# A change to a kernel

A Trainium2 kernel in Tile. Each change is traced through the code before it is run; then its result is given, and at the end why.

## The inputs

From the reference program:

~~~python
D_MODEL = 1024
BATCH = 1
SEQ = 2048
DEPTH = 1
CHUNK = 64
N_LEFT_CHUNKS = 8
HEAD_DIM = 64
D_ATT = 3 * D_MODEL // 8
D_RET = 3 * D_MODEL // 8
D_CONV = D_MODEL - D_ATT - D_RET
D_MIX = D_ATT + D_CONV + D_RET
H_ATT = D_ATT // HEAD_DIM
H_RET = D_RET // HEAD_DIM
CONV_K = 31
REL_CLIP = 128
D_FF = 4 * D_MODEL
D_PLE = 256
ROPE_THETA = 10000.0
EPS = 1e-6
SPLIT_SIZES = [D_ATT, D_ATT, D_ATT, 2 * D_CONV, D_RET, D_RET, D_RET, D_RET]
D_IN = sum(SPLIT_SIZES)
kernel_name = "hymba_style_chunk_causal_hybrid_trunk"
_first_inputs = setup_inputs
_narrow_inputs = setup_inputs
~~~

The reference program's inputs, by name, type and shape:

~~~text
x: float32 [1, 2048, 1024]
p: float32 [1, 1, 2048, 256]
norm_mix_g: float32 [1, 1024]
w_in: float32 [1, 1024, 3200]
qn_g: float32 [1, 64]
kn_g: float32 [1, 64]
rel_bias: float32 [1, 6, 257]
conv_w: float32 [1, 31, 256]
conv_b: float32 [1, 256]
conv_ln_g: float32 [1, 256]
conv_ln_b: float32 [1, 256]
conv_pw_w: float32 [1, 256, 256]
conv_pw_b: float32 [1, 256]
ret_gn_g: float32 [1, 384]
w_o: float32 [1, 1024, 1024]
norm_ffn_g: float32 [1, 1024]
w1: float32 [1, 1024, 4096]
w2: float32 [1, 4096, 1024]
norm_ple_g: float32 [1, 1024]
w_pg: float32 [1, 1024, 1024]
w_ple: float32 [1, 256, 1024]
~~~

## The kernel

This version passes the check below.

~~~python
import math
from contextlib import ExitStack
import numpy as np
import concourse.bass as bass
import concourse.tile as tile
from concourse import mybir
from concourse.masks import make_identity
from concourse._compat import with_exitstack
F32 = mybir.dt.float32
F32R = mybir.dt.float32r
AF = mybir.ActivationFunctionType
ALU = mybir.AluOpType
AX = mybir.AxisListType
P = 128
D = 1024
S = 2048
T = 512
NB = S // T
NT = T // P
KT = D // P
HD = 64
NH = 6
NPAIR = NH // 2
NTAP = 31
DC = 256
DFF = 4096
EPS = 1e-6
UNIT = 1024
HALF = 512
AHEAD = 2500
LATE = -1000
SQ = -150
AT, RT = (2, 4, 6), (3, 5, 7)
WOA = [(j, k) for ks in ((0, 1, 2, 3), (4, 5)) for j in range(2) for k in ks] + [(j, k) for j in range(2, KT) for k in range(6)]
@with_exitstack
def trunk(ctx, tc, a, out):
    nc = tc.nc
    V, A, G = nc.vector, nc.scalar, nc.gpsimd
    clk, posn = [0.0], [0.0]
    class PE:
        @staticmethod
        def matmul(o, x, y, start, stop):
            n = y.shape[-1]
            if y.dtype == F32R:
                clk[0] += max(n, 240) / 2200.0 * x.shape[0] / P
            else:
                clk[0] += max(4 * n * x.shape[-1] / P, 240) / 2200.0
            tc.keep_in_program_order(nc.tensor.matmul(o, x, y, start=start, stop=stop))
        @staticmethod
        def transpose(o, x, i):
            clk[0] += 240 / 2200.0
            tc.keep_in_program_order(nc.tensor.transpose(o, x, i))
    gp = ctx.enter_context(tc.tile_pool(name="gp", bufs=1))
    cpool = ctx.enter_context(tc.tile_pool(name="const", bufs=1))
    sp = ctx.enter_context(tc.tile_pool(name="sp", bufs=1))
    dram = ctx.enter_context(tc.tile_pool(name="dram", bufs=1, space=bass.MemoryType.DRAM))
    kept, seen = {}, {}
    ps = ctx.enter_context(tc.tile_pool(name="ps", bufs=1, space=bass.MemoryType.PSUM))
    def ctile(name, shape, src=None, dt=F32):
        t = cpool.tile(shape, dt, tag=name, name=name)
        if src is not None:
            nc.sync.dma_start(t, src)
        return t
    def stile(tag, bufs, shape, name=None, dt=F32):
        return sp.tile(list(shape), dt, tag=tag, name=name or tag, bufs=bufs)
    def rawt(name):
        return stile("raw", 2, [P, UNIT], name)
    def big(name, slot):
        return gp.tile([P, 8, T], F32R, tag=f"big{slot}", name=name, bufs=1)
    def anat(name):
        return stile("anat", 5, [P, 256], name)
    def rnat(name):
        return stile("rnat", 4, [P, 512], name)
    def etmp(name):
        return stile("et", 4, [P, 256], name)
    def tmp(name, n):
        return stile("t", 4, [P, n], name)
    def kv(name, shape=(P, 512), dt=F32):
        return stile("kv", 17, shape, name, dt)
    def cv(name, dt=F32, n=T):
        return stile("cv", 5, [P, n], name, dt)
    cnt = [0]
    def accb():
        return ps.tile([P, 512], F32, tag="acc", name="acc", bufs=2)
    def sb2(name):
        return ps.tile([P, 1024], F32, tag="s", name=name, bufs=2)
    def wide():
        cnt[0] += 1
        return accb() if cnt[0] % 4 < 2 else sb2("w")[:, :512]
    def rbank(name):
        return ps.tile([P, 512], F32, tag="r", name=name, bufs=1)
    def pob(name):
        return ps.tile([P, T], F32, tag="po", name=name, bufs=1)
    def f(t):
        return t.bitcast(F32)
    def wtile():
        return gp.tile([P, 2, 2, HALF], F32R, tag="w", name="w", bufs=6)
    def wsplit(w, x, n, eng):
        A.activation(w[:, 0, :n], x, AF.Copy)
        eng.tensor_tensor(w[:, 1, :n], x, f(w[:, 0, :n]), ALU.subtract)
    def wstage(key, u, n=HALF):
        d = kept[key] = dram.tile([P, 2, 2, n], F32, tag="k_" + key, name="k_" + key)
        nc.sync.dma_start(d, f(u)[:, :, :, :n])
    def wunit(name, i, n=HALF):
        key = name + "_".join(map(str, i))
        seen[key] = seen.get(key, 0) + 1
        with tc.high_priority(offset=AHEAD):
            u = wtile()
            if key in kept:
                nc.sync.dma_start(f(u)[:, :, :, :n], kept[key])
            else:
                raw = rawt("raw")
                nc.sync.dma_start(raw[:, : 2 * n], a[name][i])
                for c in range(2):
                    wsplit(u[:, c], raw[:, c * n : c * n + n], n, V)
        if key not in kept and seen[key] == (2 if name == "w2" else 1):
            wstage(key, u, n)
        return [u[:, 0], u[:, 1]]
    def wnat(name, p, n=HALF):
        ws = [w for i in range(4) for w in wunit(name, (p, i), n)]
        return lambda k: (ws[k][:, 0, :n], ws[k][:, 1, :n])
    def wstat(name, i):
        return blocks(wunit(name, (i,)))
    def blocks(ws):
        return lambda k: tuple(ws[k // 4][:, i, (k % 4) * P : (k % 4) * P + P] for i in range(2))
    def cost(n):
        return 3 * n / 2400.0
    def stream(name, *i):
        got = {}
        def blk(n):
            if n // 8 not in got:
                got.clear()
                got[n // 8] = wunit(name, (*i, n // 8))
            return tuple(got[n // 8][n % 8 // 4][:, s, (n % 4) * P : (n % 4) * P + P] for s in range(2))
        return blk
    def mm3s(o, x, y, start, stop):
        c = cost(o.shape[-1]) / 3
        PE.matmul(o, x[0], y[0], start=start, stop=False)
        yield c
        PE.matmul(o, x[0], y[1], start=False, stop=False)
        yield c
        PE.matmul(o, x[1], y[0], start=False, stop=stop)
    def gemm(items, nk, lag, lhs, rhs, n, evac):
        items = list(items)
        banks = {}
        for step in range((len(items) - 1) * lag + nk):
            for i, it in enumerate(items):
                k = step - i * lag
                if 0 <= k < nk:
                    if k == 0:
                        banks[i] = accb()
                    yield from mm3s(banks[i][:, :n], lhs(it, k), rhs(it, k), k == 0, k == nk - 1)
                    if k == nk - 1:
                        evac(it, banks.pop(i))
                    yield cost(n) / 3
    def tok(xh, xl, k0=0):
        return lambda t, k: (xh[:, k0 + k, t * P : t * P + P], xl[:, k0 + k, t * P : t * P + P])
    def rstd(o, var, n):
        G.tensor_tensor(o, var, nhalf[:, :n], ALU.pow)
    def split_tr(b, hi, lo, scale):
        A.activation(hi, b, AF.Copy, scale=scale)
        V.scalar_tensor_tensor(lo, b, scale, f(hi), ALU.mult, ALU.subtract)
    def stat_steps(w, nk, hi, lo, o, n):
        for k in range(nk):
            yield from mm3s(o, w(k), (hi(k), lo(k)), k == 0, k == nk - 1)
            yield cost(n) / 3
    def low_last(w, nk, hi, lo, o, n):
        c = cost(n) / 3
        for k in range(nk):
            for i in range(2):
                PE.matmul(o, w(k)[i], hi(k), start=(k + i == 0), stop=False)
                yield c
        for k in range(nk):
            PE.matmul(o, w(k)[0], lo(k), start=False, stop=(k == nk - 1))
            yield c
    def sumsq(halves, junk, ss, t):
        for j in range(2):
            A.activation(junk[j], halves[j], AF.Square, scale=1.0 / 32.0, accum_out=ss[:, 2 * t + j : 2 * t + j + 1])
    def meansq(ss, c=0, n=NT):
        v = ss[:, : 2 * NT].rearrange("p (t j) -> p t j", j=2)[:, c : c + n]
        o = ss[:, 2 * NT + c : 2 * NT + c + n]
        V.scalar_tensor_tensor(o, v[:, :, 1], EPS, v[:, :, 0], ALU.add, ALU.add)
        return o
    def rms_split(j, gidx, x, sq):
        h = cur["h"][j]
        g = ng[:, gidx, j : j + 1]
        A.activation(x[0][:, j], h, AF.Copy, scale=g)
        V.scalar_tensor_tensor(x[1][:, j], h, g, f(x[0][:, j]), ALU.mult, ALU.subtract)
        with tc.high_priority(offset=SQ):
            if j == 0:
                A.activation(sq, h, AF.Square)
            else:
                q = tmp("q", T)
                A.activation(q, h, AF.Square)
                V.tensor_tensor(sq, sq, q, ALU.add)
    def rms_rstd(r):
        b = rbank("ms")
        sq = cur["sq"]
        for t in range(NT):
            PE.matmul(b[:, t : t + 1], sq[:, t * P : t * P + P], ones, start=True, stop=True)
        v = stile("rms", 2, [P, 2 * NT])
        V.tensor_scalar(v[:, :NT], b[:, :NT], 1.0 / D, EPS, ALU.mult, ALU.add)
        rstd(v[:, NT:], v[:, :NT], NT)
        yield
        bcast(v[:, NT:], r)
        yield
    def bcast(v, r):
        b = rbank("rb")
        for t in range(NT):
            PE.transpose(b[:, t * P : t * P + P], v[:, t : t + 1].to_broadcast([P, P]), ident)
        A.activation(r, b[:, :T], AF.Copy)
    cur = {}
    W = dict(qk=5.0, st=4.5, ts=2.0, vo=1.6, r0=3.5, r1=2.4, r2=1.8, r3=11, c1=5.0, c2=4.0, c3=0.6)
    def xnorm(blk):
        xh, xl = big("xh", 0), big("xl", 1)
        cur["x"] = xh, xl
        tk = slice(blk * T, blk * T + T)
        ss = stile("xss", 1, [P, 44])
        def stats(t):
            x = [rnat("xs") for _ in range(2)]
            with tc.high_priority(offset=AHEAD):
                for j in range(2):
                    nc.sync.dma_start(x[j], a["x"][blk * T + t * P : blk * T + t * P + P, j * 512 : j * 512 + 512])
            sumsq(x, x, ss, t)
        for k in range(KT):
            raw = rnat("xraw") if blk else kv("xraw")
            with tc.high_priority(offset=AHEAD):
                nc.sync.dma_start(raw, a["xT"][k][:, tk])
            split_tr(raw, xh[:, k], xl[:, k], ng[:, 0, k : k + 1])
            if blk == 0:
                with tc.high_priority(offset=LATE):
                    q = tmp("q", T) if k else kv("sq0")
                    A.activation(q, raw, AF.Square)
                    if k:
                        V.tensor_tensor(sq, sq, q, ALU.add)
                    else:
                        sq = q
            yield
        r = ss[:, 12:16]
        if blk:
            for t in range(NT):
                stats(t)
                yield
            rstd(r, meansq(ss), NT)
        else:
            b = rbank("ms")
            for t in range(NT):
                PE.matmul(b[:, t : t + 1], sq[:, t * P : t * P + P], ones, start=True, stop=True)
            V.tensor_scalar(ss[:, 8:12], b[:, :NT], 1.0 / D, EPS, ALU.mult, ALU.add)
            rstd(r, ss[:, 8:12], NT)
        rk = ss[:, 16:40].rearrange("p (t n) -> p t n", n=NH)
        V.tensor_tensor(rk, kdec.unsqueeze(1).to_broadcast([P, NT, NH]),
                        r.unsqueeze(2).to_broadcast([P, NT, NH]), ALU.mult)
        rh = ss[:, 40:44]
        V.tensor_scalar(rh, r, 0.5, None, ALU.mult)
        cur["r"], cur["rk"], cur["rh"] = r, rk, rh
        yield
    def conv_proj(blk):
        xh, xl = cur["x"]
        hi, lo = (lambda k: xh[:, k]), (lambda k: xl[:, k])
        gls = []
        def sigmoid(b):
            sig = tmp("sig", T)
            V.tensor_tensor(sig, b, cur["R"], ALU.mult)
            A.activation(sig, sig, AF.Tanh, scale=0.5)
            V.scalar_tensor_tensor(sig, sig, 1.0, cur["R"], ALU.add, ALU.mult)
            return sig
        def glu(c, b, sig):
            gl = cv("gl", n=T + NTAP - 1)
            V.tensor_copy(gl[:, : NTAP - 1], hist[:, c])
            V.scalar_tensor_tensor(gl[:, NTAP - 1 :], b, 0.5, sig, ALU.mult, ALU.mult)
            V.tensor_copy(hist[:, c], gl[:, T:])
            gls.append(gl)
        if blk == 0:
            ss = [sb2("cvp") for _ in range(2)]
            bs = [s[:, i * 512 : i * 512 + 512] for s in ss for i in range(2)]
            for k in range(KT):
                u = cur["w"][k // 2][:, k % 2]
                for i in range(4):
                    w = tuple(u[:, x, i * P : i * P + P] for x in range(2))
                    yield from mm3s(bs[i], w, (hi(k), lo(k)), k == 0, k == KT - 1)
                    yield cost(T) / 3
        else:
            for c in range(2):
                if c == 0:
                    cur["R"] = cv("R")
                    bcast(cur["r"], cur["R"])
                b = accb()
                yield from stat_steps(wstat("wc", 2 * c), KT, hi, lo, b, T)
                sig = sigmoid(b)
                b = accb()
                yield from stat_steps(wstat("wc", 2 * c + 1), KT, hi, lo, b, T)
                glu(c, b, sig)
        def rest():
            if blk == 0:
                cur["R"] = cv("R")
                bcast(cur["r"], cur["R"])
                yield
                for c in range(2):
                    glu(c, bs[2 * c + 1], sigmoid(bs[2 * c]))
            ys = []
            with tc.high_priority(offset=LATE):
                for c in range(2):
                    gl = gls[c]
                    y = cv("y")
                    V.tensor_scalar(y, gl[:, :T], cw[:, c, 0:1], cvec[:, 0, c : c + 1], ALU.mult, ALU.add)
                    for j in range(1, NTAP):
                        V.scalar_tensor_tensor(y, gl[:, j : j + T], cw[:, c, j : j + 1], y, ALU.mult, ALU.add)
                    ys.append(y)
            cur["ys"] = ys
            yield
        if blk:
            for _ in rest():
                pass
        else:
            cur["rest"] = rest
    def load_pw():
        cur["pw"] = pww = ctile("pww", [P, 2, 2 * DC], dt=F32R)
        raw = tmp("pwraw", 512)
        nc.sync.dma_start(raw, a["pw"])
        A.activation(pww[:, 0], raw, AF.Copy)
        V.tensor_tensor(pww[:, 1], raw, f(pww[:, 0]), ALU.subtract)
        yield
    def consts():
        for t, n in ((gng, "ret_gn_g"), (geps, "geps"), (gstate, "gstate")):
            nc.sync.dma_start(t, a[n])
        yield
    def conv_mix():
        ys, pww = cur["ys"], cur["pw"]
        mh, ml = mix()
        z = [cv("z") for _ in range(2)]
        for u in range(2):
            b = rbank("cvt")
            b2 = b.rearrange("p (t n) -> p t n", n=DC)
            s6 = stile("s6", 2, [P, 20])
            for i in range(2):
                t = 2 * u + i
                for c in range(2):
                    PE.transpose(b2[:, i, c * P : c * P + P], ys[c][:, t * P : t * P + P], ident)
            for i in range(2):
                V.bn_stats(s6[:, 6 * i : 6 * i + 6], b2[:, i])
                V.bn_aggr(s6[:, 12 + 2 * i : 14 + 2 * i], s6[:, 6 * i : 6 * i + 6])
            mv = s6[:, 12:16].rearrange("p (t c) -> p t c", c=2)
            V.tensor_scalar(s6[:, 16:18], mv[:, :, 1], EPS, None, ALU.add)
            rstd(s6[:, 18:20], s6[:, 16:18], 2)
            for i in range(2):
                V.tensor_scalar(z[u][:, i * DC : i * DC + DC], b2[:, i], s6[:, 12 + 2 * i : 13 + 2 * i],
                                s6[:, 18 + i : 19 + i], ALU.subtract, ALU.mult)
            yield W["c1"], 5.0
        hl = []
        for c in range(2):
            b = rbank("cvb")
            for t in range(NT):
                PE.transpose(b[:, t * P : t * P + P], z[t // 2][:, (t % 2) * DC + c * P : (t % 2) * DC + c * P + P], ident)
            u = tmp("u", T)
            A.activation(ys[c], b, AF.Tanh, bias=cvh[:, 1, c : c + 1], scale=cvh[:, 0, c : c + 1])
            A.activation(u, b, AF.Identity, bias=cvh[:, 1, c : c + 1], scale=cvh[:, 0, c : c + 1])
            V.scalar_tensor_tensor(ys[c], ys[c], 1.0, u, ALU.add, ALU.mult)
            yh, yl = cv("yh", F32R), cv("yl", F32R)
            A.activation(yh, ys[c], AF.Copy)
            V.tensor_tensor(yl, ys[c], f(yh), ALU.subtract)
            hl.append((yh, yl))
            yield W["c2"], 3.0
        yield W["c3"]
        for c in range(2):
            b = rbank("cpw")
            w = lambda k: tuple(pww[:, i, k * DC + c * P : k * DC + c * P + P] for i in range(2))
            for k in range(2):
                for _ in mm3s(b, w(k), hl[k], k == 0, k == 1):
                    pass
            bias = cvec[:, 3, c : c + 1]
            A.activation(mh[:, c], b, AF.Identity, bias=bias)
            V.scalar_tensor_tensor(ml[:, c], b, bias, f(mh[:, c]), ALU.add, ALU.subtract)
            yield W["c2"]
    def att_proj(p):
        xh, xl = cur["x"]
        r = cur["r"]
        nats = [None] * NT
        v = kv("v", (P, NT, P))
        cur["an", p], cur["v", p] = nats, v
        def evac(t, b):
            n = anat("an")
            raw, sq = etmp("qk"), etmp("sq")
            rt = r[:, t : t + 1]
            A.activation(raw, b[:, :256], AF.Copy, scale=rt)
            A.activation(v[:, t], b[:, 256:384], AF.Copy, scale=rt)
            A.activation(sq, raw, AF.Square)
            ss = stile("ass", 4, [P, 12])
            V.tensor_reduce(ss[:, 0:4], sq.rearrange("p (g d) -> p g d", d=HD), AX.X, ALU.add)
            V.tensor_scalar(ss[:, 4:8], ss[:, 0:4], 1.0 / HD, EPS, ALU.mult, ALU.add)
            rstd(ss[:, 8:12], ss[:, 4:8], 4)
            V.tensor_tensor(n.rearrange("p (g d) -> p g d", d=HD), raw.rearrange("p (g d) -> p g d", d=HD),
                            ss[:, 8:12].unsqueeze(2).to_broadcast([P, 4, HD]), ALU.mult)
            nats[t] = n
        rhs = wnat("wa", p, 384)
        yield from gemm(range(NT), KT, 5, tok(xh, xl), lambda t, k: rhs(k), 384, evac)
    def mix():
        if "m" not in cur:
            cur["m"] = big("mh", 2), big("ml", 3)
        return cur["m"]
    def att_mix(p):
        nats, v = cur["an", p], cur["v", p]
        kprev, vprev = kvc[p]
        hs = slice(0, HD), slice(HD, P)
        q = [kv("q", dt=F32R) for _ in range(2)]
        k = [kv("k", dt=F32R) for _ in range(2)]
        b = sb2("qkT")
        for j in range(2):
            for t in range(NT):
                PE.transpose(b[:, j * T + t * P : j * T + t * P + P], nats[t][:, j * P : j * P + P], ident)
        for j, (x, gain) in enumerate(((q, qg), (k, kg))):
            split_tr(b[:, j * T : j * T + T], x[0], x[1], gain[:, 0:1])
        yield W["qk"]
        rs = stile("rs", 2, [P, 16])
        bias = []
        for h in range(2):
            bt = stile("bias", 2, [P, 640])
            with tc.high_priority(offset=200):
                nc.sync.dma_start(bt, a["bias"][2 * p + h])
            bias.append(bt)
        po = pob("po")
        def scores(t):
            x = slice(t * P, t * P + P)
            ss = [sb2("sc") for _ in range(2)]
            c0 = t * P if kprev is not None else 512
            c1 = 512 + (t + 1) * P
            segs = [(k, 0, 512, c1 - 512)]
            if kprev is not None:
                segs.append((kprev, c0, c0, 512 - c0))
            for kk, ko, so, n in segs:
                for i, (a_, b_) in enumerate(((0, 0), (0, 1), (1, 0))):
                    for h in range(2):
                        PE.matmul(ss[h][:, so : so + n], q[a_][hs[h], x], kk[b_][hs[h], ko : ko + n],
                                  start=(i == 0), stop=(i == 2))
            n = c1 - c0
            out = []
            for h, s in enumerate(ss):
                pt = tmp("pt", 640)
                nm = stile("nm", 3, [P, 1])
                V.tensor_tensor_reduce(pt[:, :n], s[:, c0:c1], bias[h][:, 640 - n :], -1.0, 3e38,
                                       ALU.add, ALU.min, nm[:, 0:1])
                A.activation(pt[:, :n], pt[:, :n], AF.Exp, bias=nm[:, 0:1], scale=-1.0,
                             accum_out=rs[:, 2 * t + h : 2 * t + h + 1])
                out.append((s, pt, c0 // P, n // P))
            return out
        def trans(t, h, s, pt, g0, nch):
            n = nch * P
            for c in range(nch):
                PE.transpose(s[:, c * P : c * P + P], pt[:, c * P : c * P + P], ident)
            pT = tmp("pT", 640)
            if h == 0:
                A.activation(pT[:, :n], s[:, :n], AF.Copy)
            else:
                V.tensor_copy(pT[:, :n], s[:, :n])
            return pT
        def values(t, pT, g0, nch):
            for c in range(nch):
                g = g0 + c
                vv = vprev[:, g] if g < 4 else v[:, g - 4]
                for h in range(2):
                    hr = slice(h * HD, h * HD + HD)
                    PE.matmul(po[hr, t * P : t * P + P], vv[:, hr], pT[h][:, c * P : c * P + P],
                              start=(c == 0), stop=(c == nch - 1))
        sc = []
        def both(t):
            sc[:] = scores(t)
            return clk[0] + W["st"]
        rdy = both(0)
        pT = span = None
        for t in range(NT):
            yield rdy - clk[0]
            if t:
                values(t - 1, pT, *span)
            pT = [trans(t, h, *sc[h]) for h in range(2)]
            span = sc[0][2:]
            yield W["ts"]
            if t < NT - 1:
                rdy = both(t + 1)
        V.reciprocal(rs[:, 8:16], rs[:, 0:8])
        rb = tmp("rb", T).rearrange("p (t n) -> p t n", n=P)
        V.tensor_copy(rb.rearrange("p t (h d) -> p (t h) d", d=HD),
                      rs[:, 8:16].unsqueeze(2).to_broadcast([P, 8, HD]))
        yield W["vo"]
        b = sb2("rT")
        for i in range(NT):
            PE.transpose(b[:, i * P : i * P + P], rb[:, i], ident)
        rT = tmp("rT", T)
        A.activation(rT, b[:, :T], AF.Copy)
        values(NT - 1, pT, *span)
        yield 0
        kvc[p] = k, v
        mh, ml = mix()
        V.tensor_tensor(rT, po, rT, ALU.mult)
        A.activation(mh[:, AT[p]], rT, AF.Copy)
        V.tensor_tensor(ml[:, AT[p]], rT, f(mh[:, AT[p]]), ALU.subtract)
        yield 0
    def ret_proj(blk, p):
        xh, xl = cur["x"]
        r, rk = cur["r"], cur["rk"]
        if p == 0:
            cs = cur["cs"] = stile("cs", 1, [P, NT, 96])
            with tc.high_priority(offset=200):
                nc.sync.dma_start(cs, a["rope"][blk])
        cs = cur["cs"]
        nats = [None] * NT
        cur["rn", p] = nats
        def evac(t, b):
            n = rnat("rn")
            raw, rb = etmp("rqk"), etmp("rb")
            rt = r[:, t : t + 1]
            A.activation(raw, b[:, :256], AF.Copy, scale=rt)
            for h in range(2):
                x = slice(256 + h * HD, 256 + h * HD + HD)
                A.activation(n[:, x], b[:, x], AF.Copy, scale=rk[:, t, 2 * p + h : 2 * p + h + 1])
            A.activation(n[:, 384:], b[:, 384:], AF.Copy, scale=cur["rh"][:, t : t + 1])
            bc = lambda x, m: x.unsqueeze(1).to_broadcast([P, m, 32])
            r4 = raw.rearrange("p (g s d) -> p g s d", s=2, d=32)
            b4 = rb.rearrange("p (g s d) -> p g s d", s=2, d=32)
            V.tensor_tensor(b4[:, :, 0], r4[:, :, 1], bc(cs[:, t, 32:64], 4), ALU.mult)
            V.tensor_tensor(b4[:, :, 1], r4[:, :, 0], bc(cs[:, t, 64:], 4), ALU.mult)
            V.tensor_tensor(n[:, :256].rearrange("p (g d) -> p g d", d=32), raw.rearrange("p (g d) -> p g d", d=32),
                            bc(cs[:, t, :32], 8), ALU.mult)
            V.tensor_tensor(n[:, :256], n[:, :256], rb, ALU.add)
            e = etmp("e")[:, :P]
            A.activation(e, n[:, 384:], AF.Tanh)
            V.scalar_tensor_tensor(n[:, 384:], e, 1.0, n[:, 384:], ALU.add, ALU.mult)
            nats[t] = n
        rhs = wnat("wr", p)
        yield from gemm(range(NT), KT, 5, tok(xh, xl), lambda t, k: rhs(k), 512, evac)
    def ret_mix(p):
        ns = cur["rn", p]
        hrs = slice(0, HD), slice(HD, P)
        now, nxt = st[p]
        rm = stile("rm", 1, [P, 2, P])
        nc.sync.dma_start(rm, a["rmask"][:, 2 * p : 2 * p + 2])
        st[p].reverse()
        b = rbank("rkv")
        for t in range(NT):
            for h, hr in enumerate(hrs):
                PE.matmul(b[hr, t * P + h * HD : t * P + h * HD + HD], ns[t][:, P + h * HD : P + h * HD + HD],
                          ns[t][:, 256 + h * HD : 256 + h * HD + HD], start=True, stop=True)
        states = [now] + stm + [nxt]
        for t in range(NT):
            for hr in hrs:
                V.scalar_tensor_tensor(states[t + 1][hr, hr], states[t][hr, hr], gstate[hr, p : p + 1],
                                       b[hr, t * P + hr.start : t * P + hr.stop], ALU.mult, ALU.add)
        yield W["r0"], 3.5
        b = rbank("rqT")
        for t in range(NT):
            PE.transpose(b[:, t * P : t * P + P], ns[t][:, :P], ident)
        qT = stile("rq", 1, [P, T])
        for h, hr in enumerate(hrs):
            V.tensor_copy(qz[hr, :, h], b[hr].rearrange("p (t n) -> p t n", n=P))
        A.activation(qT, b, AF.Copy)
        yield W["r1"], 2.4
        b = rbank("rkT")
        for t in range(NT):
            PE.transpose(b[:, t * P : t * P + P], ns[t][:, P : 2 * P], ident)
        kT = stile("ro", 1, [P, T], "rk")
        A.activation(kT, b, AF.Copy)
        yield W["r1"], 2.4
        at = stile("rat", 1, [P, NT, 2 * P])
        mask = rm.rearrange("p h n -> p (h n)").unsqueeze(1).to_broadcast([P, 2, 2 * P])
        for u in range(2):
            b = rbank("rsc")
            for i in range(2):
                t = 2 * u + i
                PE.matmul(b[:, i * 256 : i * 256 + 256], kT[:, t * P : t * P + P],
                          qz[:, t].rearrange("p h n -> p (h n)"), start=True, stop=True)
            V.tensor_tensor(at[:, 2 * u : 2 * u + 2], b.rearrange("p (t n) -> p t n", n=256), mask, ALU.mult)
            yield W["r2"]
        b = rbank("rout")
        for t in range(NT):
            PE.matmul(b[:, t * P : t * P + P], qT[:, t * P : t * P + P], states[t], start=True, stop=False)
            for h in range(2):
                PE.matmul(b[:, t * P + h * HD : t * P + h * HD + HD], at[:, t, h * P : h * P + P],
                          ns[t][:, 256 + h * HD : 256 + h * HD + HD], start=False, stop=(h == 1))
        o = stile("ro", 1, [P, T])
        A.activation(o, b, AF.Copy)
        g6 = stile("g6", 1, [P, 80])
        mv = g6[:, 48:64].rearrange("p (g c) -> p g c", c=2)
        for g in range(8):
            V.bn_stats(g6[:, 6 * g : 6 * g + 6], o[:, g * HD : g * HD + HD])
            V.bn_aggr(g6[:, 48 + 2 * g : 50 + 2 * g], g6[:, 6 * g : 6 * g + 6])
        V.tensor_tensor(g6[:, 64:72].rearrange("p (t h) -> p t h", h=2), mv[:, :, 1].rearrange("p (t h) -> p t h", h=2),
                        geps[:, 2 * p : 2 * p + 2].unsqueeze(1).to_broadcast([P, NT, 2]), ALU.add)
        rstd(g6[:, 72:80], g6[:, 64:72], 8)
        o3 = o.rearrange("p (g d) -> p g d", d=HD)
        V.tensor_tensor(o3, o3, mv[:, :, 0].unsqueeze(2).to_broadcast([P, 8, HD]), ALU.subtract)
        V.tensor_tensor(o3, o3, g6[:, 72:80].unsqueeze(2).to_broadcast([P, 8, HD]), ALU.mult)
        for t in range(NT):
            x = slice(t * P, t * P + P)
            V.tensor_tensor(o[:, x], o[:, x], ns[t][:, 384:], ALU.mult)
        yield W["r3"]
        mh, ml = mix()
        b = rbank("roT")
        for t in range(NT):
            PE.transpose(b[:, t * P : t * P + P], o[:, t * P : t * P + P], ident)
        split_tr(b, mh[:, RT[p]], ml[:, RT[p]], gng[:, p : p + 1])
        yield 0
    def wo_a(blk):
        mh, ml = mix()
        tk = slice(blk * T, blk * T + T)
        h = cur["h"] = [kv("h") for _ in range(KT)]
        with tc.high_priority(offset=AHEAD):
            for j in range(KT):
                nc.sync.dma_start(h[j], a["xT"][j][:, tk])
        w = stream("w_oa")
        banks = {}
        for i, (j, k) in enumerate(WOA):
            if k == 0:
                banks[j] = accb()
            yield from mm3s(banks[j], w(i), (mh[:, k], ml[:, k]), k == 0, k == 5)
            if k == 5:
                with tc.high_priority(offset=60):
                    V.tensor_tensor(h[j], h[j], banks.pop(j), ALU.add)
            yield cost(T) / 3
    def wo_b():
        mh, ml = mix()
        h = cur["h"]
        x = cur["x2"] = big("xh", 0), big("xl", 1)
        sq = cur["sq"] = rnat("sq")
        cur["r2"] = None
        w = stream("w_ob")
        for j in range(KT):
            b = wide()
            for k in range(2):
                yield from mm3s(b, w(2 * j + k), (mh[:, 6 + k], ml[:, 6 + k]), k == 0, k == 1)
                if k == 1:
                    with tc.high_priority(offset=60):
                        V.tensor_tensor(h[j], h[j], b, ALU.add)
                    rms_split(j, 1, x, sq)
                yield cost(T) / 3
        del cur["m"]
    def norm2():
        r = cv("r2")
        for _ in rms_rstd(r):
            yield
        cur["r2"] = r
    def ffn1(g):
        hid = cur["hid", g] = big("hid", 2 + g % 2)
        xh, xl = cur["x2"]
        held = []
        def evac(j, b):
            r = tmp("r", T)
            s = tmp("s", T)
            V.scalar_tensor_tensor(r, b, 0.0, cur["r2"], ALU.max, ALU.mult)
            A.activation(hid[:, j], r, AF.Square)
            A.activation(s, r, AF.Square)
            V.tensor_tensor(hid[:, 4 + j], s, f(hid[:, j]), ALU.subtract)
        for j in range(4):
            b = wide()
            steps = (low_last if g == j == 0 else stat_steps)(wstat("w1", 4 * g + j), KT, lambda k: xh[:, k], lambda k: xl[:, k], b, T)
            for c in steps:
                while held and cur["r2"] is not None:
                    evac(*held.pop(0))
                yield c
            held.append((j, b))
        while held:
            evac(*held.pop(0))
    def ffn2(g, last):
        h, hid = cur["h"], cur["hid", g]
        if last:
            x = cur["x3"] = big("xh", 0), big("xl", 1)
            sq = cur["sq"] = cv("sq")
        w = stream("w2", g)
        for j in range(KT):
            b = wide()
            for k in range(4):
                yield from mm3s(b, w(4 * j + k), (hid[:, k], hid[:, 4 + k]), k == 0, k == 3)
                if k == 3:
                    V.tensor_tensor(h[j], h[j], b, ALU.add)
                    if last:
                        rms_split(j, 2, x, sq)
                yield cost(T) / 3
    def late():
        x = cur["x3"] = big("xh", 2), big("xl", 3)
        sq = cur["sq"] = rnat("sq")
        for j in range(KT):
            rms_split(j, 2, x, sq)
            yield
    def late_rstd():
        cur["r3"] = stile("ro", 1, [P, T], "r3")
        yield from rms_rstd(cur["r3"])
    def ple_load(blk):
        pt = cur["pt"] = []
        with tc.high_priority(offset=AHEAD):
            for k in range(2):
                raw = tmp("praw", T)
                nc.sync.dma_start(raw, a["pT"][k][:, blk * T : blk * T + T])
                ph, pl = f(rnat("ph")).bitcast(F32R), f(rnat("pl")).bitcast(F32R)
                A.activation(ph, raw, AF.Copy)
                V.tensor_tensor(pl, raw, f(ph), ALU.subtract)
                pt.append((ph, pl))
        yield
    def gate(blk, half):
        xh, xl = cur["x3"]
        h = cur["h"]
        tk = slice(blk * T, blk * T + T)
        pt = cur["pt"]
        w = stream("w_g", half)
        held = []
        for i in range(4):
            j = 4 * half + i
            end = blk == NB - 1 and j == KT - 1
            ws = [w(10 * i + k) for k in range(10)]
            for x in (slice(0, T // 2), slice(T // 2, T)) if end else (slice(0, T),):
                n = x.stop - x.start
                gt = tmp("gate", T)[:, :n]
                o = None
                for k in (*range(2), *range(2, 10)) if j == 0 else (*range(2, 10), *range(2)):
                    if k == 0:
                        o = e = sb2("ple")[:, :n]
                    elif k == 2:
                        o = b = accb()[:, :n]
                    y = pt[k] if k < 2 else (xh[:, k - 2], xl[:, k - 2])
                    yield from mm3s(o, ws[k], (y[0][:, x], y[1][:, x]), k in (0, 2), k in (1, 9))
                    if k == 9:
                        V.tensor_tensor(gt, b, cur["r3"][:, x], ALU.mult)
                        A.activation(gt, gt, AF.Tanh, scale=0.5)
                    if k == (9 if j == 0 else 1):
                        V.scalar_tensor_tensor(gt, gt, 1.0, e, ALU.add, ALU.mult)
                        V.scalar_tensor_tensor(h[j][:, x], gt, 0.5, h[j][:, x], ALU.mult, ALU.add)
                        held.append((out[j * P : j * P + P, blk * T + x.start : blk * T + x.stop], h[j][:, x]))
                    if held and (end or k == 6):
                        nc.sync.dma_start(*held.pop())
                    yield cost(n) / 3
        while held:
            nc.sync.dma_start(*held.pop())
    kvc = [(None, None)] * NPAIR
    ng_ = DFF // 512
    segs, start = [], {}
    total = [0.0]
    def seg(name, gen, c):
        start[name] = (total[0], c)
        segs.append(gen)
        total[0] += c
    cP, cA = 32 * cost(512), 32 * cost(384)
    for b in range(NB):
        seg(("conv", b), lambda b=b: conv_proj(b), cP)
        if b:
            for half in range(2):
                seg(("gate", b - 1, half), lambda b=b, half=half: gate(b - 1, half), cP + 8 * cost(512))
        for p in range(NPAIR):
            seg(("ap", b, p), lambda p=p: att_proj(p), cA)
            seg(("rp", b, p), lambda b=b, p=p: ret_proj(b, p), cP)
        seg(("woa", b), lambda b=b: wo_a(b), 48 * cost(512))
        seg(("wob", b), wo_b, 16 * cost(512))
        seg(("g1", b, 0), lambda: ffn1(0), cP)
        for g in range(ng_):
            if g + 1 < ng_:
                seg(("g1", b, g + 1), lambda g=g: ffn1(g + 1), cP)
            seg(("g2", b, g), lambda b=b, g=g: ffn2(g, g == ng_ - 1 and b == NB - 1), cP)
    for half in range(2):
        seg(("gate", NB - 1, half), lambda half=half: gate(NB - 1, half), cP + 8 * cost(512))
    tasks = []
    AS, RS, RT0, CS, CE, RE, LE, LF, NE, NF, GE, GF, AS0, CS0, CE0 = 0.4, 0.35, 0.09, 0.4, 0.5, 0.95, 0.4, 0.7, 0.4, 0.55, 0.16, 0.22, 0.4, 0.5, 0.5
    def at(name, frac):
        s, c = start[name]
        return s + frac * c
    def spread(n, t0, t1):
        return [t0 + (t1 - t0) * i / (n - 1) for i in range(n)]
    def place(gen, ts):
        tasks.append([ts, gen, None])
    chains = [[], [], []]
    rfree = [0.0]
    slow = [1.0]
    def chain(i, gen, start, end):
        chains[i].append([start, end, gen, None, 0.0])
    L = NB - 1
    place(load_pw, [at(("ap", 0, 0), 0.5)])
    place(lambda: first, [at(("conv", 0), 0.9)])
    place(lambda: cur["rest"](), [at(("ap", 0, 0), 0.03), at(("ap", 0, 0), 0.07)])
    place(consts, [at(("rp", 0, 0), 0.3)])
    for b in range(NB):
        if b:
            place(lambda b=b: xnorm(b), spread(13, at(("g2", b - 1, 6), 0.05), at(("g2", b - 1, 7), 0.95)))
            place(late, spread(8, at(("conv", b), 0.01), at(("conv", b), LE)))
            place(lambda b=b: ple_load(b - 1), [at(("conv", b), 0.3)])
            place(late_rstd, [at(("conv", b), LF), at(("conv", b), LF + 0.28)])
        if b:
            chain(2, conv_mix, at(("ap", b, 1), 0.6), at(("rp", b, 2), 0.9))
        else:
            chain(2, conv_mix, at(("ap", b, 2), 0.1), at(("rp", b, 2), 0.9))
        for p in range(NPAIR):
            nxt = ("rp", b, p + 1) if p < 2 else ("wob", b)
            chain(0, lambda p=p: att_mix(p), at(("rp", b, p), AS if b or p else AS0), at(nxt, AS if p < 2 else 0.0))
            chain(1, lambda p=p: ret_mix(p), at(("ap", b, p + 1), RS) if p < 2 else at(("woa", b), RT0),
                  at(nxt, RE if p < 2 else 0.0))
        place(norm2, [at(("g1", b, 0), NE), at(("g1", b, 0), NF)])
    place(lambda: ple_load(L), [at(("g2", L, 7), 0.0)])
    place(late_rstd, [at(("gate", L, 0), GE), at(("gate", L, 0), GF)])
    def advance(pos):
        posn[0] = pos
        slow[0] = 1.2 if pos < at(("woa", 0), 0.0) else 1.0
        for t in list(tasks):
            while t[0] and t[0][0] <= pos:
                t[0].pop(0)
                if t[2] is None:
                    t[2] = t[1]()
                next(t[2], None)
            if not t[0]:
                for _ in t[2]:
                    pass
                tasks.remove(t)
        for c in chains:
            while c and c[0][0] <= pos:
                t = c[0]
                if t[1] > pos and clk[0] < (t[4] if c is chains[0] else max(t[4], rfree[0])):
                    break
                if t[3] is None:
                    t[3] = t[2]()
                try:
                    d = next(t[3])
                    d, r = d if isinstance(d, tuple) else (d, 2.0)
                    t[4] = clk[0] + d * slow[0] + 0.01
                    if c is not chains[0]:
                        rfree[0] = clk[0] + r * slow[0]
                except StopIteration:
                    c.pop(0)
    with tc.high_priority(offset=AHEAD):
        nhalf = ctile("nhalf", [P, 8])
        G.memset(nhalf, -0.5)
        ng = ctile("ng", [P, 3, KT])
        ident = ctile("ident", [P, P])
        make_identity(nc, ident)
        ones = ctile("ones", [P, 1])
        A.activation(ones, nhalf[:, 0:1], AF.Copy, scale=-2.0)
        kdec = ctile("kdec", [P, NH], a["kdec"])
    first = xnorm(0)
    with tc.high_priority(offset=4 * AHEAD):
        nc.sync.dma_start(ng, a["norm_g"])
    cur["w"] = []
    for k in range(KT):
        c = k % 2
        if c == 0:
            raw, u = rawt("raw"), wtile()
            cur["w"].append(u)
        x = raw[:, c * HALF : c * HALF + HALF]
        with tc.high_priority(offset=2 * AHEAD):
            if k == 0:
                nc.sync.dma_start(x, a["wk"][k])
            next(first)
            if k:
                nc.sync.dma_start(x, a["wk"][k])
            wsplit(u[:, c], x, HALF, V)
    qg = ctile("qg", [P, 1], a["qn_g"])
    V.tensor_scalar(qg, qg, HD ** -0.5, None, ALU.mult)
    kg = ctile("kg", [P, 1], a["kn_g"])
    cw = ctile("cw", [P, 2, NTAP], a["conv_w"])
    cvec = ctile("cvec", [P, 4, 2], a["cvec"])
    cvh = ctile("cvh", [P, 2, 2])
    V.tensor_scalar(cvh, cvec[:, 1:3], 0.5, None, ALU.mult)
    gng = ctile("gng", [P, NPAIR])
    geps = ctile("geps", [P, NH])
    gstate = ctile("gstate", [P, NPAIR])
    hist = ctile("hist", [P, 2, NTAP - 1])
    G.memset(hist, 0.0)
    qz = ctile("qz", [P, NT, 2, P])
    G.memset(qz, 0.0)
    st = []
    for p in range(NPAIR):
        st.append([ctile(f"st{p}{i}", [P, P]) for i in range(2)])
        for x in st[p]:
            G.memset(x, 0.0)
    stm = [ctile(f"stm{i}", [P, P]) for i in range(NT - 1)]
    for x in stm:
        G.memset(x, 0.0)
    pos = 0.0
    for gen in segs:
        for c in gen():
            pos += c
            advance(pos)
    advance(1e9)
def _consts():
    pos = np.arange(S, dtype=np.float32)
    inv = np.float32(10000.0) ** (-np.arange(0, HD, 2, dtype=np.float32) / np.float32(HD))
    ang = pos[:, None] * inv[None, :]
    cs = np.concatenate([np.cos(ang), -np.sin(ang), np.sin(ang)], axis=1).astype(np.float32)
    rope = cs.reshape(NB, NT, P, 96).transpose(0, 2, 1, 3)
    g = 1.0 - 2.0 ** (-5.0 - np.arange(NH, dtype=np.float64))
    lg = np.log(g)
    n = np.arange(P)
    k_, q_ = n[:, None], n[None, :]
    same = (k_ // 64) == (q_ // 64)
    dist = np.where(same, np.abs(q_ - k_), q_ - k_)
    keep = same | (q_ > k_)
    ex = dist - (q_ + 1) - (127 - k_)
    mask = np.where(keep[:, None, :], np.exp(lg[None, :, None] * ex[:, None, :]), 0.0)
    qd = np.exp(lg[None, :] * (n[:, None] + 1)) / 8.0
    kd = np.exp(lg[None, :] * (127 - n[:, None]))
    gst = np.repeat(np.exp(lg * P).reshape(NPAIR, 2).T, HD, axis=0)
    c = lambda x: np.ascontiguousarray(x, dtype=np.float32)
    return dict(rope=c(rope), rmask=c(mask), kdec=c(kd), geps=c(EPS / (qd * qd)), gstate=c(gst))
def _layout(i):
    c = np.ascontiguousarray
    o = {}
    o["x"] = i["x"][0]
    o["pT"] = c(i["p"][0, 0].T).reshape(2, P, S)
    o["xT"] = c(i["x"][0].T).reshape(KT, P, S)
    o["norm_g"] = c(np.stack([i["norm_mix_g"][0], i["norm_ffn_g"][0], i["norm_ple_g"][0]]).reshape(3, KT, P).transpose(2, 0, 1))
    win = i["w_in"][0]
    def units(cols, nu):
        n = cols.shape[1]
        nk = cols.shape[0] // (nu * P)
        return cols.reshape(nu, nk, P, n).transpose(0, 2, 1, 3).reshape(nu, P, nk * n)
    def pair(offs, p):
        return np.concatenate([win[:, f + p * P : f + p * P + P] for f in offs], axis=1)
    o["wa"] = c(np.stack([units(pair((0, 384, 768), p), 4) for p in range(NPAIR)]))
    o["wr"] = c(np.stack([units(pair((1664, 2048, 2432, 2816), p), 4) for p in range(NPAIR)]))
    o["wc"] = c(np.concatenate([units(win[:, f : f + P], 1) for f in (1408, 1152, 1536, 1280)]))
    o["wk"] = c(np.stack([win[:, f : f + P] for f in (1408, 1152, 1536, 1280)], axis=1).reshape(KT, P, 4 * P))
    o["pw"] = c(units(i["conv_pw_w"][0], 1)[0])
    wo = i["w_o"][0].reshape(8, P, D)[[3, 4, 0, 5, 1, 6, 2, 7]].reshape(D, D)
    def blocks(w, order):
        b = [w[k * P : k * P + P, j * P : j * P + P] for j, k in order]
        return np.concatenate(b, axis=1).reshape(P, -1, 8 * P).transpose(1, 0, 2)
    o["w_oa"] = c(blocks(wo, WOA))
    o["w_ob"] = c(blocks(wo, [(j, k) for j in range(KT) for k in (6, 7)]))
    w1 = i["w1"][0]
    o["w1"] = c(np.concatenate([units(w1[:, f : f + P], 1) for f in range(0, DFF, P)]))
    w2 = i["w2"][0]
    o["w2"] = c(np.stack([blocks(w2, [(j, 4 * g + k) for j in range(KT) for k in range(4)]) for g in range(8)]))
    wg = np.concatenate([i["w_ple"][0], i["w_pg"][0]], axis=0)
    o["w_g"] = c(np.stack([blocks(wg, [(4 * f + j, k) for j in range(4) for k in range(10)]) for f in range(2)]))
    q = np.arange(P)[:, None]
    j = np.arange(640)[None, :]
    rel = np.clip(512 + q - j, -128, 128) + 128
    dead = ((q < 64) & (j >= 576)) | ((q >= 64) & (j < 64))
    o["bias"] = c(np.where(dead[None], np.float32(-1e30), i["rel_bias"][0][:, rel]))
    o["qn_g"] = c(np.tile(i["qn_g"][0], 2)[:, None])
    o["kn_g"] = c(np.tile(i["kn_g"][0], 2)[:, None])
    o["conv_w"] = c(i["conv_w"][0].T.reshape(2, P, NTAP).transpose(1, 0, 2))
    o["cvec"] = c(np.stack([i[k][0].reshape(2, P) for k in ("conv_b", "conv_ln_g", "conv_ln_b", "conv_pw_b")]).transpose(2, 0, 1))
    o["ret_gn_g"] = c(i["ret_gn_g"][0].reshape(NPAIR, P).T)
    o.update(_consts())
    return o
def kernel(**inputs):
    import concourse.bacc as _bacc
    from concourse.bass_utils import run_bass_kernel_spmd as _run
    nc = _bacc.Bacc("TRN2", target_bir_lowering=False, num_devices=1, dynamic_dma_scratch_size=1024)
    arrays, aps = {}, {}
    for name, arr in _layout({k: np.asarray(v) for k, v in inputs.items()}).items():
        arr = np.ascontiguousarray(arr)
        arrays[f"in_{name}_dram"] = arr
        aps[name] = nc.dram_tensor(f"in_{name}_dram", arr.shape, mybir.dt.from_np(arr.dtype), kind="ExternalInput").ap()
    o = nc.dram_tensor("out_0_dram", (D, S), F32, kind="ExternalOutput").ap()
    with tile.TileContext(nc) as tc:
        trunk(tc, aps, o)
    r = _run(nc, [arrays], core_ids=[0])
    return np.ascontiguousarray(r.results[0]["out_0_dram"].T).reshape(1, S, D)
~~~

## The check

Each version is built for the chip and then run in the instruction-level simulator with its race detector on. The run must end, and the outputs must be finite and agree with the reference within bounds. A version can fail by a data race, a semaphore race, a deadlock, NaN or inf, wrong values, a read of memory that it has not written, or a refusal by the build. The simulator fills memory that was never written with NaN and refuses most reads of bytes that still belong to an earlier tile. Tile gives a tile its slot at its first write; tiles of one tag take their slots in the order in which the code first writes them, while other ready work may be reordered; a deadlock over slots is found when the kernel is built.

## Change 1, to the kernel above

~~~diff
--- before.py
+++ after.py
@@ -828,8 +828,6 @@
         A.activation(ones, nhalf[:, 0:1], AF.Copy, scale=-2.0)
         kdec = ctile("kdec", [P, NH], a["kdec"])
     first = xnorm(0)
-    with tc.high_priority(offset=4 * AHEAD):
-        nc.sync.dma_start(ng, a["norm_g"])
     cur["w"] = []
     for k in range(KT):
         c = k % 2
@@ -837,12 +835,13 @@
             raw, u = rawt("raw"), wtile()
             cur["w"].append(u)
         x = raw[:, c * HALF : c * HALF + HALF]
-        with tc.high_priority(offset=2 * AHEAD):
+        with tc.high_priority(offset=AHEAD if k else 2 * AHEAD):
+            next(first)
+        with tc.high_priority(offset=2 * AHEAD if k else 3 * AHEAD):
+            nc.sync.dma_start(x, a["wk"][k])
             if k == 0:
-                nc.sync.dma_start(x, a["wk"][k])
-            next(first)
-            if k:
-                nc.sync.dma_start(x, a["wk"][k])
+                nc.sync.dma_start(ng, a["norm_g"])
+        with tc.high_priority(offset=AHEAD):
             wsplit(u[:, c], x, HALF, V)
     qg = ctile("qg", [P, 1], a["qn_g"])
     V.tensor_scalar(qg, qg, HD ** -0.5, None, ALU.mult)
~~~

### Trace

1. The diff, in order.
- Hunk 1 removes the DMA of `a["norm_g"]` into `ng` (tag "ng", [P, 3, KT], 24 fp32 per partition), which stood between `first = xnorm(0)` and the k loop.
- Hunk 2a: `next(first)` now comes first in every trip, at offset AHEAD (2*AHEAD for k = 0). The `wk` DMA into `x` follows it at 2*AHEAD (3*AHEAD for k = 0).
- Hunk 2b: for k = 0 only, the `ng` DMA is issued after the `wk` DMA.
- Hunk 2c: `wsplit` moves to its own block at AHEAD. No shape, tag, buffer count or PSUM bank changes.

2. The `wk` loads. Tag "raw" has bufs=2, each [P, 1024] fp32. Trips 0 and 1 fill columns 0:512 and 512:1024 of tile 0, trips 2 and 3 fill tile 1, trips 4 and 5 fill tile 2 (slot 0 again), and trips 6 and 7 fill tile 3. Tile 2 takes its slot after the `wsplit` reads of tile 0. Those readers stand earlier in the code (trips 0 and 1) and need only `raw` and `u`. The first-write order of the tag stays 0, 1, 2, 3, so no slot cycle arises here.

3. The weight tiles. Tag "w" has bufs=6 and the loop takes four tiles. In trip k, `wsplit(u[:, c], x, HALF, V)` still comes after the DMA into `x`, as trace order requires. For k = 3 the order is `next`, DMA into tile 1 columns 512:1024, then split into `u[:, 1]`; for k = 7 the same holds on tile 3. The changed priority alters only which ready instruction goes first. The dependency of the split on the DMA stays.

4. What does `next(first)` run? `xnorm` is a generator, so `first = xnorm(0)` executes none of its body. The first `next` in trip 0 allocates `xh, xl`, takes `raw = kv("xraw")`, issues the `xT[0]` DMA, and calls `split_tr(raw, xh[:, k], xl[:, k], ng[:, 0, k : k + 1])`. It then records the square at LATE and stops at `yield`. Every priority block inside closes before the yield, so nesting is intact.

5. Who writes `ng` before that call? `split_tr` contains `A.activation(hi, b, AF.Copy, scale=scale)` and `V.scalar_tensor_tensor(lo, b, scale, f(hi), ALU.mult, ALU.subtract)`, both with `scale` = `ng[:, 0, 0:1]`, a per-partition pointer operand. Before it in the code stand `ng = ctile("ng", [P, 3, KT])`, whose `src` is None and therefore issues no DMA, then the identity, `ones` and `kdec`. None of them writes `ng`. The one write, `nc.sync.dma_start(ng, a["norm_g"])`, now comes after `next(first)` returns. Two reads of `ng` are thus traced ahead of its only write.

6. Could the higher priority of the `ng` DMA (3*AHEAD against 2*AHEAD for the readers) put it first anyway? Dependencies are recorded as each instruction is traced, from the history of accesses to the tile. At the moment of the two reads there is no writer to depend on. The later DMA sees two earlier readers and becomes a write-after-read, which must wait for them. Priority picks among ready instructions and does not turn that edge around. The readers therefore precede the load.

7. What do the readers meet? `ng` gets its slot at its first write, so at trip 0 it holds nothing written. Tag "ng" in pool "const" has one tile, and no earlier tile's contents give meaning to those bytes. The access is a read of never-written memory. For k = 1 to 7, the reads of `ng[:, 0, k : k + 1]` follow the DMA in the code and are ordered after it.

8. Is there a cycle instead? The reader needs the tile's place, and the writer that gives the place waits for the reader. Whether the builder would report that as a slot cycle or as an unwritten read is not shown by the printed lines. The root condition is the unwritten read in both cases.

9. Remaining places. `rms_split` reads `ng[:, gidx, j : j + 1]` much later and is covered. The `ng` DMA and the `wk` DMA share the sync queue but touch disjoint tiles. `sq` accumulation in `xnorm` is unchanged.

10. Weighing. The premature read in trip 0 happens on every schedule, since trace order fixes it. Nothing in the buffer rotation adds an earlier fault. The forecast is a failure as a read of unwritten memory, with a build deadlock over the slot as the lesser alternative.

Verdict before the run: it reads memory that it has not written, or goes out of bounds (chance of passing: 3 in 100).

### Result

The version read memory that it had not written, or went out of bounds.

~~~text
RuntimeError: Attempt to read data for sbuf tensor ng_71 (id: 7) accessed memory that's uninitialized
~~~

## Trying a fix

Steps 5 to 7 found this fault: the message's sbuf tensor `ng_71` is the tile `ng`, read uninitialized by trip 0's `split_tr`. The repair must trace the `norm_g` load before `next(first)`; only that line moves, so the new order and priorities otherwise stay.

~~~diff
--- before.py
+++ after.py
@@ -837,9 +837,9 @@
         x = raw[:, c * HALF : c * HALF + HALF]
         with tc.high_priority(offset=AHEAD if k else 2 * AHEAD):
+            if k == 0:
+                nc.sync.dma_start(ng, a["norm_g"])
             next(first)
         with tc.high_priority(offset=2 * AHEAD if k else 3 * AHEAD):
             nc.sync.dma_start(x, a["wk"][k])
-            if k == 0:
-                nc.sync.dma_start(ng, a["norm_g"])
         with tc.high_priority(offset=AHEAD):
             wsplit(u[:, c], x, HALF, V)
~~~

The single load of `ng` now precedes both readers in the trace, so they depend on it. The `wk[0]` load keeps the larger offset, 3*AHEAD against 2*AHEAD. No tile, buffer count or space total changes, and `ng` has its own tag. The changed priorities of `wsplit` and `next(first)` alter only which ready instruction goes first, and the run already got past the build with them. A pass is likely. Chance of passing: 93 in 100.

The patched version passed the check.

The run confirms that tracing the load before `next(first)` closes the fault; the patched version was not run on a chip. The patch cures it. It adds no order beyond the load before its readers, and gives up a small part of the change: the `ng` load drops from 3*AHEAD to 2*AHEAD and stands before the `wk[0]` load in the code. The code shows no other place to mend.

## Why change 1 failed

Tile records dependencies as instructions are traced, so a read depends only on writes that stand before it, and a later load can only wait for that read. Before the change, the `ng` DMA stood between `first = xnorm(0)`, which runs none of the body, and the loop with the first `next(first)`.

A chip would be harmed too (not run). By the code, the norm gain for `k = 0` would be whatever bytes lie in SBUF, and it scales `xh[:, 0]` and `xl[:, 0]`, which feed block 0's conv, attention and retention projections.

The trace in hindsight. Steps 4 and 5 decided it: step 4 ran the generator to its first `yield`, and step 5 found no write of `ng` traced before that call. Step 6 correctly kept priority from rescuing the order. Step 8 left open a deadlock over the slot, resting on unprinted builder behaviour; the result settles it, since the program was built and the simulator refused the read. Its sentence that the reader needs a place that only the waiting writer gives would make a cycle, and the build found none. The trace named no second fault, and the pass of the patched version shows none behind the first.

To carry over. When a load is moved relative to a `next()` on a generator, run the generator body to its `yield` and check that the bytes it reads are written earlier in the order in which the instructions are traced, which need not be the order of the lines in the file. A higher priority on the later load does not make it the producer of reads already traced.
